# A change to a kernel

A Trainium2 kernel in Tile. Each change is traced through the code before it is run; then its result is given, and at the end why.

## The inputs

From the reference program:

~~~python
D_MODEL = 1024
BATCH = 1
SEQ = 128
DEPTH = 1
DEC_BATCH = 1
DEC_SEQ = 2048
PAST_LEN = 128
GRID_W = 64
W_BR = 512
N_BRANCH = 3
H_A = 4
DK = 128
DV = 128
CONV_K = 3
DELTA_CHUNK = 64
G_B = 4
CH_B = W_BR // G_B
CHUNK_B = 128
G_C = 4
CH_C = W_BR // G_C
N_IN = 3 * W_BR + 4 * H_A + 6 * W_BR + N_BRANCH * D_MODEL
EPS = 1e-6
kernel_name = 'hybrid_delta_sgu_fourier_flow_step'
_drawn_inputs = setup_inputs
def setup_inputs(seed: int = 0) -> dict:
    key = jax.random.key(seed)
    ks = jax.random.split(key, 24)
    nrm = lambda k, s: jax.random.normal(k, s, jnp.float32)
    dt = jnp.exp(jax.random.uniform(ks[8], (DEPTH, 2, H_A), jnp.float32) * (np.log(0.1) - np.log(0.001)) + np.log(0.001))
    return {
        'x_prompt': nrm(ks[0], (BATCH, SEQ, D_MODEL)),
        'x_sample': nrm(ks[1], (DEC_BATCH, DEC_SEQ, D_MODEL)),
        'state_delta': 0.5 * nrm(ks[2], (DEC_BATCH, DEPTH, 2, H_A, DK, DV)),
        'c': nrm(ks[3], (DEC_BATCH, D_MODEL)),
        'c_ctx': nrm(ks[4], (D_MODEL,)),
        'ln_g': 1.0 + 0.05 * nrm(ks[5], (DEPTH, D_MODEL)),
        'w_ada': 0.5 * D_MODEL ** -0.5 * nrm(ks[6], (DEPTH, D_MODEL, 3 * D_MODEL)),
        'b_ada': 0.02 * nrm(ks[7], (DEPTH, 3 * D_MODEL)),
        'w_in': D_MODEL ** -0.5 * nrm(ks[9], (DEPTH, D_MODEL, N_IN)),
        'conv_w': CONV_K ** -0.5 * nrm(ks[10], (DEPTH, CONV_K, 3 * W_BR)),
        'a_log': jnp.log(jax.random.uniform(ks[11], (DEPTH, 2, H_A), jnp.float32, 1.0, 16.0)),
        'dt_bias': dt + jnp.log(-jnp.expm1(-dt)),
        'o_norm_g': 1.0 + 0.05 * nrm(ks[12], (DEPTH, DV)),
        'sgu_norm_g': 1.0 + 0.05 * nrm(ks[13], (DEPTH, W_BR)),
        'w_spatial': CHUNK_B ** -0.5 * nrm(ks[14], (DEPTH, G_B, CHUNK_B, CHUNK_B)),
        'b_spatial': 1.0 + 0.02 * nrm(ks[15], (DEPTH, G_B, CHUNK_B)),
        'w_branch': W_BR ** -0.5 * nrm(ks[16], (DEPTH, N_BRANCH, W_BR, D_MODEL)),
        'w_out': D_MODEL ** -0.5 * nrm(ks[17], (DEPTH, D_MODEL, D_MODEL)),
        'final_g': 1.0 + 0.05 * nrm(ks[18], (D_MODEL,)),
    }
def setup_inputs(seed=0):
    import zlib
    import numpy as np
    out = dict(_drawn_inputs(seed))
    spreads = {}
    factors = {'state_delta': 4.312, 'o_norm_g': 8.0, 'sgu_norm_g': 8.0, 'b_spatial': 8.0}
    for name, (base, spread) in spreads.items():
        noise = np.random.default_rng([zlib.crc32(name.encode()), seed]).standard_normal(out[name].shape)
        drawn = base * np.exp(spread * noise) if base else spread * noise
        out[name] = __import__('jax').numpy.asarray(drawn.astype(out[name].dtype))
    for name, factor in factors.items():
        out[name] = (out[name] * factor).astype(out[name].dtype)
    return out
~~~

## The kernel

This version passes the check below. Parts that the changes do not touch are left out, as marked.

~~~python
import math
from contextlib import ExitStack
import numpy as np
import concourse.bass as bass
import concourse.tile as tile
from concourse import mybir
from concourse._compat import with_exitstack
F32 = mybir.dt.float32
F16 = mybir.dt.float16
I32 = mybir.dt.int32
BF16 = mybir.dt.bfloat16
AF = mybir.ActivationFunctionType
# ... lines 13 to 16 left out
P = 128
# ... lines 18 to 34 left out
QUADS = [(0, 512, 512, 0), (1024, 1536, 512, 512), (2048, 2112, 64, 1024)]
# ... lines 36 to 50 left out
def _const_array():
# ... lines 52 to 71 left out
    for n_, (kind, k) in enumerate(planes):
# ... lines 73 to 86 left out
    def bd(ms):
        m = np.zeros((P, P))
        for n_, x in enumerate(ms):
# ... lines 90 to 96 left out
    c32 = np.ascontiguousarray(np.concatenate([out[n_] for n_, _ in _CONSTS], 1).astype(np.float32))
# ... lines 98 to 132 left out
class _W:
    pass
class _InTurn:
# ... lines 136 to 146 left out
    def queued(self):
        e = self.engine.engine
        newest = next((i for i in reversed(self.tc.nc.cur_bb.bb.instructions) if i.engine == e), None)
        return ExitStack() if newest is None else self.tc.issue_after(newest)
@with_exitstack
def hybrid_flow_kernel(ctx: ExitStack, tc: tile.TileContext, x_prompt, x_sample, state_delta, c, c_ctx, w_ada,
# ... lines 153 to 158 left out
    def nm(s):
        uid[0] += 1
        return f"{s}_{uid[0]}"
    def pool(stack, name, bufs, **kw):
        return stack.enter_context(tc.tile_pool(name=name, bufs=bufs, **kw))
    def sb(pl, shape, tag, dt=F32, bufs=None):
        kw = {} if bufs is None else {"bufs": bufs}
        return pl.tile(list(shape), dt, tag=tag, name=nm(tag), **kw)
    cp = pool(ctx, "cp", 1)
    xnp = pool(ctx, "xnp", 1)
    wp = pool(ctx, "wp", 2)
    drp = pool(ctx, "drp", 1, space=DRAM)
    ps_mm = pool(ctx, "ps_mm", 3, space=PSUM)
# ... lines 172 to 174 left out
    ep = pool(ctx, "ep", 2)
# ... lines 176 to 214 left out
        n_ = t.shape[-1] // 4
# ... lines 216 to 230 left out
        st = sb(wp, [P, nkt, cols], "wst" if cols == P else tag + "st", bufs=2 if cols == P else 1)
# ... lines 232 to 234 left out
    def converting(w, st, nkt, cols=P, hi=None, lo=None, tag="w", bufs=5, nth=0):
# ... lines 236 to 252 left out
        if isx is None:
            w.own = inv
# ... lines 255 to 259 left out
    def convert(st, nkt, *args, **kw):
        w = _W()
        for _ in converting(w, st, nkt, *args, **kw):
            pass
# ... lines 264 to 266 left out
    def gemm_T(ps, w, c0, rh, rl, nkt=KT, start=True, stop=True):
        for k in range(nkt):
# ... lines 269 to 271 left out
            if k % 2:
                pace.part(rh.shape[-1] / 400)
# ... lines 274 to 283 left out
    for i, (n_, g) in enumerate(_blocks()):
        if n_ == C_G:
            break
        wlist.append((w_blk[i], KT, "z" if n_ == C_ZA else "v" if n_ == C_V else "w", 4))
        if n_ >= C_G:
            n_ = (n_ - C_G) // D
            wlist.append((w_brb[n_, g], 4, "b", 2, n_ * KT + g))
# ... lines 291 to 293 left out
    def read_next(p_=None):
        if p_ is not None:
            st = sb(p_, [P, D], "ab", bufs=7).rearrange("p (k c) -> p k c", k=KT)
            load(st, wlist[len(wread)][0].rearrange("p (k c) -> p k c", k=KT))
            wread.append(st)
        elif len(wread) < min(len(wdone) - len(wsteps) + 2, len(wlist)):
            src, nkt, tag, bufs = wlist[len(wread)][0:4]
            wread.append(read_w(src, nkt))
    def begin():
# ... lines 303 to 307 left out
        wdone.append(_W())
        wsteps.append(converting(wdone[i], wread[i], wlist[i][1], tag=wlist[i][2], bufs=wlist[i][3], nth=(wlist[i] + (0,))[4]))
        return True
    def weight_step():
# ... lines 312 to 315 left out
        if wsteps or begin():
            if next(wsteps[0], 1):
                wsteps.pop(0)
                wlate[0] = 2
    def fetch(upto):
        goal[0] = max(goal[0], min(upto, len(wlist)))
# ... lines 322 to 332 left out
    class Pace:
        def __init__(self):
            self.gen, self.acc, self.quota, self.fine, self.given = None, 0.0, 1.0, False, 0.0
        def start(self, gen, quota):
            self.gen, self.acc, self.quota = gen, 0.0, quota
# ... lines 338 to 345 left out
        def steps(self, us):
            self.acc += us
            while self.gen is not None and self.acc >= self.quota:
                self.acc -= self.quota
                if next(self.gen, 0) == 0:
                    self.gen = None
        def drain(self):
            while self.gen is not None:
                if next(self.gen, 0) == 0:
                    self.gen = None
    pace = Pace()
# ... lines 357 to 364 left out
    convw = lambda j, ct: pc[:, 8 + j * 12 + ct:8 + j * 12 + ct + 1]
# ... lines 366 to 374 left out
    def ada_sum(acc, st, ks, fresh=True):
        for i, k in enumerate(ks):
# ... lines 377 to 385 left out
    def row_blocks(t0, tn):
        xs = []
        for j in range(tn // P):
            xs.append(sb(p0p, [P, D], "ab", bufs=7))
# ... lines 390 to 399 left out
        n_ = xss.shape[-1]
# ... lines 401 to 404 left out
        n_ = rs.shape[-1]
# ... lines 406 to 454 left out
        out, n_ = (ms, 4) if i else (sh, 6)
# ... lines 456 to 468 left out
    p_ = block_pair(0)
# ... lines 470 to 472 left out
    adr = row_copy(p_)
# ... lines 474 to 479 left out
    p_ = block_pair(2)
# ... lines 481 to 485 left out
    adr = row_copy(p_)
# ... lines 487 to 492 left out
    p_ = block_pair(4)
    fetch(2)
    while begin():
        pass
    step0, step1 = [lambda w_=w_: next(w_, 0) for w_ in wsteps[:2]]
    step0()
    adr = row_copy(p_)
# ... lines 500 to 507 left out
    p_ = block_pair(8)
# ... lines 509 to 511 left out
    adr = row_copy(p_)
# ... lines 513 to 515 left out
    p_ = block_pair(10)
# ... lines 517 to 520 left out
    adr = row_copy(p_)
# ... lines 522 to 546 left out
    def silu_za(ti, gs, mid=None):
        t0, tn = TBS[ti]
# ... lines 549 to 554 left out
        for i, phase in enumerate(phases):
# ... lines 556 to 562 left out
    def finish(ti, gs, pss):
        t0, tn = TBS[ti]
        for g, ps in zip(gs, pss):
            sg = sb(ep, [P, tn], "sg", bufs=4)
            A.activation(sg, ps, AF.Sigmoid, scale=zaw[g].inv)
            V.scalar_tensor_tensor(sg, ps, zaw[g].inv, sg, ALU.mult, ALU.mult)
            if szlate:
                SY.dma_start(*szlate.pop())
            szlate.append((szD[g, :, t0:t0 + tn], sg))
# ... lines 572 to 578 left out
    for ti, (t0, tn) in enumerate(TBS):
# ... lines 580 to 591 left out
        for k in range(KT):
            x, hi, _ = part_of(k)
# ... lines 594 to 597 left out
            if ti == 0 and k == 1:
                for w in wdone[:2]:
                    V.tensor_mul(w.inv, w.own, isx)
            if k == 3 and late is not None:
                finish(*late)
        if ti == 0:
            fetch(4)
            while begin():
                pass
            two = wsteps[:]
            for w in two:
                next(w)
            zaw.extend(wdone[:4])
            wnext[0] = 4
            for k in range(KT):
                if k == 3:
                    for w in two:
                        next(w)
                if k < 6:
                    low(k)
            def others():
                for w in two:
                    next(w)
                low(6)
                low(7)
                for w in two:
                    next(w, 0)
# ... lines 625 to 664 left out
    SY.dma_start(*szlate.pop())
# ... lines 666 to 684 left out
    v4.extend(sb(v4p, [P, 4, KT, P], n_, F16) for n_ in ("v4hi", "v4lo"))
    a1 = ExitStack()
    a1p = pool(a1, "a1p", 2)
    def decays():
# ... lines 689 to 707 left out
        blob = sb(dq, [P, 2, WB], "tok").rearrange("p d x -> p (d x)")
# ... lines 709 to 712 left out
        dtb = sb(a1p, [P, 2, H], "dtb", bufs=1)
        al = sb(a1p, [P, 2, H], "al", bufs=1)
# ... lines 715 to 748 left out
        V.tensor_scalar(flat(neg), flat(eg), -1.0 / FS, None, ALU.mult)
        yield 1
        gamR = dram("gamR", [2, NCH * H, P])
        for d in range(2):
            pt = bank(ps_d, [HN, P])
            PE.transpose(pt, flat(gam)[:, d * HN:(d + 1) * HN], ident)
            gr = sb(a1p, [HN, P], "gr", bufs=1)
            V.tensor_copy(gr, pt)
            SY.dma_start(gamR[d], gr)
        negs = cst[:, _COFF["neg_f"][0]:_COFF["neg_b"][1]].rearrange("p (d o i) -> p d o i", d=2, o=1).to_broadcast([P, 2, H, P])
        def rows_of(t):
            if t % 5 in (0, 1):
                row = sb(dq, [P, 2, WB], "dc", bufs=2)
            elif t % 5 == 2:
                row = sb(dq, [P, 1024], "E").rearrange("p (d x) -> p d x", d=2)
            else:
                if t % 5 == 3:
                    xb[0] = sb(dq, [P, 2048], "XB")
                row = xb[0][:, (t % 5 - 3) * 1024:(t % 5 - 2) * 1024].rearrange("p (d x) -> p d x", d=2)
            row = row.rearrange("p d (h i) -> p d h i", h=H)
            for d in range(2):
                SY.dma_start(row[:, d], gamR[d, t * H:(t + 1) * H, :].rearrange("h (o i) -> o h i", o=1).to_broadcast([P, H, P]))
            return row
        def flush(t, row):
            A.activation(row, row, AF.Exp)
            A.dma_start(decD[t], row.rearrange("p d h i -> p d (h i)"))
        xb = [None]
        ready = [rows_of(t) for t in range(3)]
        yield 1
        last = None
        for t in range(NCH):
            if t + 3 < NCH:
                ready.append(rows_of(t + 3))
            row = ready[t]
            g4 = gam[:, :, t, :].rearrange("p d (h o) -> p d h o", o=1).to_broadcast([P, 2, H, P])
            V.tensor_tensor(row, row, g4, ALU.subtract)
            V.tensor_tensor(row, row, negs, ALU.min)
            yield 1
            if last is not None:
                flush(*last)
            last = (t, row)
            yield 1
        flush(*last)
        yield 1
    def as_pair(hi, lo, src, s):
        made = A.activation(hi, src, AF.Copy, scale=s)
        V.scalar_tensor_tensor(lo, src, s, hi, ALU.mult, ALU.subtract)
        return made
    x2 = (xh, xl)
    sD = [dram(f"s{p_}", [P, 4, 2, 4, cn], F16) for p_, (_, _, cn, _) in enumerate(QUADS)]
    tD = dram("tw", [4, P, 4, 2 * 4 * P], F16)
# ... lines 800 to 810 stand in the diff
                V.tensor_tensor(f22, f21, f22, ALU.add)
                G.tensor_tensor(f21, f11, f21, ALU.subtract)
                yield 1
# ... lines 814 to 828 stand in the diff
            raw = sb(a1p, [P, LP], "raw")
            G.memset(raw[:, 0:1], 0.0)
            G.memset(raw[:, NS + 1:NS + 3], 0.0)
            G.memset(raw[:, LP - 1:LP], 0.0)
            for t0, tn in TBS:
                flip[0] ^= 1
                ps = bank(ps_d if flip[0] else ps_mm, [P, tn])
                gemm_T(ps, w, 0, xh[:, :, t0:t0 + tn], xl[:, :, t0:t0 + tn])
                o = t0 + 1 if t0 < NS else t0 + 3
# ... lines 838 to 847 stand in the diff
            V.scalar_tensor_tensor(y, raw[:, 2:LP], convw(2, ct), y, ALU.mult, ALU.add)
            for c0 in range(0, LP - 2, CQ):
                c1 = min(c0 + CQ, LP - 2)
                A.activation(raw[:, 1 + c0:1 + c1], y[:, c0:c1], AF.Sigmoid)
                G.tensor_tensor(y[:, c0:c1], y[:, c0:c1], raw[:, 1 + c0:1 + c1], ALU.mult)
            G.dma_start(qkvD[ct], y)
            if ct < 4 or ct > 7:
                A.activation(raw[:, 1:LP - 1], y, AF.Square, accum_out=vqs[:, ct:ct + 1])
    wsn = sb(ep, [P, WB], "st", bufs=3).rearrange("p (g q) -> p g q", g=4)
# ... lines 857 to 864 stand in the diff
    kvD = [dram(f"kv{t}", [P, 2, WB]) for t in range(NCH)]
    nD = [[dram(f"n{d}_{t}", [P, 2, WB], F16) for t in range(NCH)] for d in range(2)]
    qkD = [[dram(f"qk{d}_{t}", [P, 2, WB], F16) for t in range(NCH)] for d in range(2)]
    ofD = [dram(f"of{t}", [P, WB]) for t in range(NCH)]
    obD = [dram(f"br{n}", [4, P, NTOK]) for n in range(3)]
    oss = [sb(cp, [P, 20], f"oss{n}") for n in range(3)]
    GROUPS = [[16], list(range(0, 4)), list(range(4, 8)), list(range(8, 12)), list(range(12, 16))]
    ndD = [dram(f"nd{g}", [2, len(ts), H, P, 32]) for g, ts in enumerate(GROUPS)]
    eD = [dram(f"ei{g}", [2, 32, len(ts), H * 512], F16) for g, ts in enumerate(GROUPS)]
    hs = lambda h: slice(h * P, (h + 1) * P)
    def chunk_off(t):
        return t * P if t < 16 else NS + 2
    def bc(col, n):
        return col.rearrange("p (h o) -> p h o", o=1).to_broadcast([P, H, n])
    d2 = pool(dl, "dqc", 1, side="right")
    def rows(part, t):
        x = sb(d2, [P, H, P], "kq" if part else "qr", bufs=3 if part else 2)
        SY.dma_start(x, qkvD[part * 4:part * 4 + 4, :, chunk_off(t):chunk_off(t) + P].rearrange("h p t -> p h t"))
        return x
    owed = []
    def late(pairs=(), made=None):
        while owed and (made is None or len(owed) > 1):
            with tc.issue_after((made or owed[-1][1]).ins):
                for dst, src in owed.pop(0)[0]:
                    A.dma_start(dst, src)
        if made is not None:
            owed.append((list(pairs), made))
            with tc.issue_after(made.ins):
                if extra:
                    A.dma_start(*extra.pop(0))
    extra = []
    def prep(g, ci, t, nxt, held):
        tok = sb(dq, [P, 2, WB], "tok")
        ss = sb(dq, [P, 2, H], "ss2", bufs=2)
        cur = dict(held)
        def turned(part):
            ps = bank(ps_d, [P, WB])
            for h in range(H):
                PE.transpose(ps[:, hs(h)], cur[part][:, h, :], ident)
            return ps
        def norm(ps, i):
            sq = sb(dq, [P, WB], "sq")
            for h in range(H):
                A.activation(sq[:, hs(h)], ps[:, hs(h)], AF.Square, accum_out=ss[:, i, h:h + 1])
            V.tensor_scalar(ss[:, i, :], ss[:, i, :], EPS, None, ALU.add)
            G.tensor_tensor(ss[:, i, :], ss[:, i, :], mhalf.to_broadcast([P, H]), ALU.pow)
        def more(key, make):
            if nxt is not None:
                held[key] = make()
        more(1, lambda: rows(1, nxt))
# ... lines 915 to 923 left out
        qr = cur[0].rearrange("p h x -> p (h x)")
# ... lines 925 to 938 left out
        dc = cur["dc"]
# ... lines 940 to 970 left out
        dc = sb(dq, [P, 2, WB], "dc", bufs=2)
        SY.dma_start(dc, decD[t])
        return dc
    def base_inverse(g):
# ... lines 975 to 978 left out
        E = sb(dq, [P, 1024], "E")
# ... lines 980 to 985 left out
        for _ in range(8):
# ... lines 987 to 1018 left out
    def level(d, t):
# ... lines 1020 to 1024 left out
        b0 = a0 = d
        if len(wide) < 2:
            wide.append([zeroed(2 * H * P, f"R16{k}"), zeroed(2 * H * 64, f"T16{k}"), d])
# ... lines 1028 to 1042 left out
        first, second = slice(64 * a0, 64 * a0 + 64), slice(64 - 64 * a0, 128 - 64 * a0)
        for i in range(3):
# ... lines 1045 to 1047 left out
            src = nD[d][t].rearrange("(a b m) l x -> m a b l x", a=2, b=2)[:, :, b0, i // 2]
            i0 = 32 * (1 - b0)
            for a in range(2):
                SY.dma_start(N3[gi, a, 0:WB - 96], src[:, a, i0 + 64 * a:i0 + 64 * a + WB - 96])
        n_ = sb(dq, [P, 2, WB], "sn", F16, bufs=2)
# ... lines 1053 to 1055 left out
        for h in range(H):
            for a in range(2):
                mm(ps[:, h, a], Nf[:, a * WB + h * P:a * WB + h * P + P], ES[:, h, 2 * a + b0, 0, wT])
# ... lines 1059 to 1062 left out
        for b in range(2):
            G.tensor_copy(T16[rows(a0, b), :, :, b], ES[0:32, :, 2 * a0 + b, :, wT])
# ... lines 1065 to 1070 left out
        for h in range(H):
            c0 = h * 512 + (2 * a0 + 1 - b0) * 128 + wR * 32
            mm(ps2[:, h], Ef[:, c0:c0 + P], Qf[:, h * 64 + a0 * 32:h * 64 + a0 * 32 + 32])
        for h in range(H):
            mm(ps1[:, h], Qf[:, h * 64:h * 64 + P], ES[:, h, 1 - b0::2, 0, wR])
# ... lines 1076 to 1079 left out
        negated(*[T16[rows(a0, 1 - b0), :, l, b0] for l in range(2)], ps2[0:32])
        for a in (1 - a0, a0):
            negated(*[R16[rows(a, b0), :, l, 2 * a + 1 - b0] for l in range(2)], ps1[32 * a:32 * a + 32, :, a, :])
# ... lines 1083 to 1095 left out
        half = slice(2 - 2 * a0, 4 - 2 * a0)
# ... lines 1097 to 1126 left out
    def scan():
        order = [(d, s_, t) for d in range(2) for s_, t in enumerate([16] + (list(range(16)) if d == 0 else list(range(15, -1, -1))))]
# ... lines 1129 to 1143 left out
        R = next(lev)
        for _ in range(14):
            yield 1
        for i in range(3):
            with tc.issue_after(newest[0].ins):
                next(lev)
            if i == 1:
                nlev = level(*order[1][::2])
                R2 = next(nlev)
            for _ in range(3):
                yield 1
        att = iter(())
        for i_, (d, s_, t) in enumerate(order):
# ... lines 1157 to 1173 left out
            next(lev, None)
            yield 1
            next(att, None)
            yield 1
            next(lev, None)
            yield 1
            next(nlev, None)
            yield 1
            next(att, None)
# ... lines 1183 to 1196 left out
            next(nlev, None)
            later = level(*order[i_ + 2][::2]) if i_ < 32 else iter(())
            R3 = next(later, None)
            yield 1
            next(att, None)
# ... lines 1202 to 1213 left out
                    st = sb(dq, [P, WB], "of")
# ... lines 1215 to 1222 left out
            next(nlev, None)
# ... lines 1224 to 1227 left out
            for _ in att:
                pass
# ... lines 1230 to 1232 left out
        for _ in att:
            yield 1
    def finish(t, o):
        of = sb(dq, [P, WB], "of")
# ... lines 1237 to 1250 left out
        A.activation(of, o, AF.Square, accum_out=oss[0][:, t:t + 1])
# ... lines 1252 to 1254 left out
        s0 = sb(dq, [P, 2, WB], "tok")
# ... lines 1256 to 1258 left out
        A.activation(sb(dq, [P, 1024], "E"), s0.rearrange("p d x -> p (d x)"), AF.Square, scale=math.sqrt(8.0), accum_out=vqs[:, 4:5])
# ... lines 1260 to 1271 left out
    def delta():
        nonlocal dq
        seq = [(g, ci, t) for g, ts in enumerate(GROUPS) for ci, t in enumerate(ts)]
        held = {1: rows(1, 16), 2: rows(2, 16), 0: rows(0, 16), "dc": decay_rows(16)}
        yield from bounds()
        base = iter(())
        for i_, (g, ci, t) in enumerate(seq):
# ... lines 1279 to 1283 left out
            for n_, _ in enumerate(prep(g, ci, t, seq[i_ + 1][2] if i_ < 16 else None, held)):
                yield 1
                if next(base, 0):
# ... lines 1287 to 1293 left out
        for _ in base_inverse(4):
# ... lines 1295 to 1301 left out
        pace.quota, pace.fine = SCAN, True
# ... lines 1303 to 1305 left out
    pace.start(delta(), QUOTA)
    def silu_unit(ti, w, out_scale=None):
        t0, tn = TBS[ti]
        ps = bank(ps_mm, [P, tn])
        gemm_T(ps, w, 0, xh[:, :, t0:t0 + tn], xl[:, :, t0:t0 + tn])
        sg = sb(ep, [P, tn], "sg", bufs=4)
        with tc.high_priority():
            A.activation(sg, ps, AF.Sigmoid, scale=w.inv)
        with tc.high_priority():
            V.scalar_tensor_tensor(sg, ps, w.inv if out_scale is None else out_scale, sg, ALU.mult, ALU.mult)
        return sg
    def gate_unit(n, g, ti, w, src, sg=None, out_scale=None):
        t0, tn = TBS[ti]
        own = sg is None
        if own:
            sg = silu_unit(ti, w, out_scale)
        o = sb(ep, [P, tn], "st", bufs=3)
        G.tensor_tensor(o, sg, src, ALU.mult)
        A.activation(sg, o, AF.Square, accum_out=oss[n][:, g * 5 + ti:g * 5 + ti + 1])
        G.dma_start(obD[n][g, :, t0:t0 + tn], o)
        pace.tick(tn / 100 if own else 0.2)
# ... lines 1327 to 1343 left out
    vinv = sb(ep, [P, 4], "vinv", bufs=1)
    for i in range(4):
        V.tensor_copy(vinv[:, i:i + 1], vw[i].inv)
    def spatial(t, vn):
# ... lines 1348 to 1353 left out
        vout.append((t, vs))
    def vstore(made):
        t, vs = vout.pop(0)
# ... lines 1357 to 1359 left out
    for t in range(NCH):
# ... lines 1361 to 1366 left out
        vn = sb(ep, [P, WB], "sg", bufs=4).rearrange("p (i c) -> p i c", i=4)
# ... lines 1368 to 1370 left out
        v2 = sb(ep, [P, WB], "st", bufs=3).bitcast(F16).rearrange("p (l x) -> p l x", l=2)
# ... lines 1372 to 1384 left out
        pace.tick(5.2)
# ... lines 1386 to 1393 left out
    for t0, tn in TBS:
        SY.dma_start(vnext[:, t0:t0 + tn], vsD[0][:, t0:t0 + tn])
    for g in range(4):
# ... lines 1397 to 1401 left out
        for ti, (t0, tn) in enumerate(TBS):
# ... lines 1403 to 1407 left out
            pace.tick(tn / 100)
# ... lines 1409 to 1412 left out
    for n_, (a, b) in _COFF.items():
# ... lines 1414 to 1424 left out
    for g in range(4):
        xw, zw = getw(2, 2)
        for gh in range(1):
# ... lines 1428 to 1445 left out
            for q in range(0, NCH, 4):
                qn = min(4, NCH - q)
                ps = bank(ps_mm, [P, qn, P])
                for i in range(qn):
                    t = q + i
                    gemm_N(ps[:, i, :], xh[:, :, t * P:(t + 1) * P], xl[:, :, t * P:(t + 1) * P], xw, 0, P)
                    pace.part(1.5)
# ... lines 1453 to 1458 left out
                pace.tick(1.5 * qn)
# ... lines 1460 to 1490 left out
            for q4 in range(5):
                if q4 < 3:
                    fronts.append(silu_unit(q4, zw, zs))
                    pace.tick(4.0)
                nx = rows_in(q4) if q4 < 4 else None
                if held is not None:
                    rows_out(q4 - 1, held)
                    pace.tick(2.5)
# ... lines 1499 to 1504 left out
            for ti, (t0, tn) in enumerate(TBS):
# ... lines 1506 to 1512 left out
    bwp.append(pool(mr_, "bwp", 1))
# ... lines 1514 to 1516 left out
    def branch_scale(n, cols):
        ss = sb(ep, [P, 1], "bss2")
        V.tensor_reduce(ss, oss[n][:, 0:cols], AX.X, ALU.add)
        V.tensor_copy(bsums[:, n:n + 1], ss)
        return scales(ss, ep, "bsc")
    def branch_block(n, s, t0, tn):
        def loaded(g):
            st = sb(ep, [P, tn], "st", bufs=3)
            SY.dma_start(st, obD[n][g, :, t0:t0 + tn])
            return st
        sts = [loaded(g) for g in range(3)]
        yield
        for g in range(4):
            if g == 1:
                sts.append(loaded(3))
            st = sts[g]
# ... lines 1533 to 1535 left out
    def merge(n, first, inv, each=None, then=None, step=None):
        steps, sinv = iter(()), None
        for db in range(KT):
            gw, bw = getw(2, 2)
            binv = sb(ep, [P, 2], "binv")
# ... lines 1541 to 1546 left out
            for h0, hn, tbs in HALVES:
# ... lines 1548 to 1550 left out
                for t0, tn in tbs:
                    if first and db == 0:
                        for tb in TBS[0:2] if t0 == 0 else TBS[TBS.index((t0, tn)) + 1:][:1]:
                            for _ in branch_block(n, s1_, *tb):
                                pass
                    ps = bank(ps_mm, [P, tn])
                    gemm_T(ps, gw, 0, xh[:, :, t0:t0 + tn], xl[:, :, t0:t0 + tn])
                    sg = sb(ep, [P, tn], "sg", bufs=4)
                    with tc.high_priority():
                        gated_[0] = A.activation(sg, ps, AF.Sigmoid, scale=gw.inv)
# ... lines 1561 to 1563 left out
                    if first:
                        with tc.high_priority():
                            V.scalar_tensor_tensor(mr, ps, binv[:, 1:2], sg, ALU.mult, ALU.mult)
                    else:
                        with tc.high_priority():
                            V.scalar_tensor_tensor(sg, ps, binv[:, 1:2], sg, ALU.mult, ALU.mult)
                        G.tensor_tensor(mr, mr, sg, ALU.add)
# ... lines 1571 to 1573 left out
                    pace.tick(tn * MT)
                    if sinv is not None:
                        for _ in steps:
                            pass
                        steps = branch_block(then[0], s_, t0, tn)
                        next(steps, 0)
                (SY if first else G).dma_start(mD[db][:, h0:h0 + hn], mrow)
        for _ in steps:
            pass
        return sinv
    gateD = dram("gate", [2, D])
    def gate_rows():
        for blk in range(4):
# ... lines 1587 to 1589 left out
                st = sb(wp, [P, 4, 256], "wst", bufs=2)
                SY.dma_start(st, w_ada_[k0 * P:(k0 + 4) * P, cs].rearrange("(k p) c -> p k c", p=P))
                yield from ada_sum(acc, st, range(k0, k0 + 4), k0 == 0)
            gr = sb(ep, [P, 512], "st", bufs=3)[0:2, 0:256]
            SY.dma_start(gr, b_ada_[None, cs].to_broadcast([2, 256]))
            ps = bank(ps_x, [2, 256])
            for g in range(2):
                mm(ps, sel[:, g, :], acc[:, g, :], g == 0, g == 1)
            V.tensor_add(gr, ps, gr)
            SY.dma_start(gateD[:, blk * 256:(blk + 1) * 256], gr)
    gates = gate_rows()
    def out_w():
        for j in range(4):
            sts = [sb(wop, [P, KT, P], "osts") for _ in range(2)]
            for st, i in zip(sts, (j, j + 4)):
                SY.dma_start(st, w_outb[i].rearrange("p (k c) -> p k c", c=P))
            yield 1
            yield 1
            ss = sb(wop, [P, 2], "oss2")
            for i in range(2):
                with tc.issue_after(gated_[0].ins):
                    A.activation(sb(wop, [P, KT, P], "slot", F16), sts[i], AF.Square, accum_out=ss[:, i:i + 1])
                yield 1
            sb16 = sb(wop, [P, 1], "oss2b", BF16)
            V.tensor_add(sb16, ss[:, 0:1], ss[:, 1:2])
            s, inv = scales(None, wop, "osc", sb16)
            for i in (j, j + 4):
                V.tensor_copy(winv[:, i:i + 1], inv)
            yield 1
            def put(dst, src):
                slot = sb(wop, [P, 2, 4, P], "slot", F16)
                as_pair(slot[:, 0], slot[:, 1], src, s)
                SY.dma_start(dst, slot.rearrange("p l k c -> p l (k c)"))
            for i in range(2):
                for q in range(2):
                    put(woD[j + 4 * i, :, :, q * 512:(q + 1) * 512], sts[i][:, halves[q]])
                    yield 1
            b11, b21, b12, b22 = [st[:, q] for st in sts for q in halves]
            for q, out, x, y in ((0, b11, b12, b11), (2, b12, b22, b12), (1, b22, b22, b11), (3, b21, b21, b22)):
                G.tensor_tensor(out, x, y, ALU.subtract)
                yield 1
                put(tD[q, :, j, :].rearrange("p (l x) -> p l x", l=2), out)
    weights_out = out_w()
    s1_, inv_ = branch_scale(1, 20)
    inv_ = merge(1, True, inv_, then=(2, 20), step=lambda db: next(weights_out, 0) if 0 < db < 6 else 0)
    def finish_delta(db):
        if db == KT - 1:
            pace.drain()
            queued[0] = True
            cs_.close()
            last_.append(pool(last_s, "last", 1, side="right"))
# ... lines 1641 to 1646 stand in the diff
        for j in (1, 2, 3) if i is None else (i,):
            with tc.issue_after(taken.pop()) if taken else ExitStack():
                for q_ in (p_, 2) if p_ else (p_,):
                    cn = QUADS[q_][2]
# ... lines 1651 to 1657 stand in the diff
        if db > 3 and db < KT - 1:
            next(weights_out, 0)
            next(weights_out, 0)
        if 1 < db and early:
            i = early.pop(0)
            st = sb(ep, [P, 512], "st", bufs=3)
            SY.dma_start(st, w_brb[0, i])
            with tc.issue_after(gated_[0].ins):
                A.activation(st, st, AF.Square, accum_out=bsums[:, 3 + i:4 + i])
    gscale = sb(cp, [P, 4 * 4], "gscale")
    ginv = sb(cp, [P, 4], "ginv")
    wgD = dram("wg", [4, 4, 2, P, KT * P], F16)
    wbD = dram("wb", [4, 2, 2, P, 4 * P], F16)
    w_gate = len(_blocks()) - KT
    class pair_weights:
        def __init__(self, i, again):
            self.gen = self.stored(i) if again else self.made(i)
            self.due = next(self.gen)
        def upto(self, u):
            while self.due is not None and self.due <= u:
                self.due = next(self.gen, None)
        def stored(self, i):
            pair = lambda: [sb(wp, [P, KT, P], n_, F16, bufs=4) for n_ in ("whi", "wlo")]
            self.inv = ginv[:, i:i + 1]
            yield 1
            self.branch = [[sb(wq_[0], [P, 4, P], n2, F16, bufs=4) for n2 in ("bhi", "blo")] for _ in range(2)]
            for n_ in range(2):
                for l in range(2):
                    SY.dma_start(self.branch[n_][l], wbD[i, n_, l].rearrange("p (k c) -> p k c", c=P))
            for due, w_, names in ((3, 0, ("b11", "t2")), (5, 1, ("b21", "t3")), (8, 2, ("t1", "t4")), (10, 3, ("b22",))):
                yield due
                ts = pair()
                for l in range(2):
                    SY.dma_start(ts[l][:, 0:4 * len(names)], wgD[i, w_, l][:, 0:512 * len(names)].rearrange("p (k c) -> p k c", c=P))
                for n_, name in enumerate(names):
                    setattr(self, name, [t[:, 4 * n_:4 * n_ + 4] for t in ts])
        def made(self, i):
            yield 1
            js = (i, i + 4)
            sts = [sb(wp, [P, KT, P], "wst", bufs=2) for _ in js]
            for st, j in zip(sts, js):
                SY.dma_start(st, w_blk[w_gate + j].rearrange("p (k c) -> p k c", c=P))
            bst = sb(wq_[0], [P, 2, 4, P], "bst")
            for n_, j in enumerate(js):
                SY.dma_start(bst[:, n_], w_brb[0, j].rearrange("p (k c) -> p k c", c=P))
            t2 = sb(wq_[0], [P, 4, P], "wt2")
            t_ = gscale[:, 4 * i:4 * i + 4]
            self.inv = ginv[:, i:i + 1]
            s = t_[:, 1:2]
            yield 3
            ss = sb(wp, [P, 2], "wss2", bufs=2)
            for n_, st in enumerate(sts):
# ... lines 1710 to 1716 left out
            _, inv = exponents(ps, t_)
# ... lines 1718 to 1728 left out
            b11, b21, b12, b22 = [st[:, q] for st in sts for q in halves]
# ... lines 1730 to 1743 left out
            self.t1 = put(w2, 0, sts[0])
# ... lines 1745 to 1748 left out
            for n_, j in enumerate(js):
                b = [sb(wq_[0], [P, 4, P], n2, F16, bufs=4) for n2 in ("bhi", "blo")]
                as_pair(b[0], b[1], bst[:, n_], bs_[:, j:j + 1])
                self.branch.append(b)
# ... lines 1753 to 1758 left out
            for n_, b in enumerate(self.branch):
# ... lines 1760 to 1762 left out
    for _ in weights_out:
        pass
# ... lines 1765 to 1767 left out
    for p_, (_, b0, cn, _) in enumerate(QUADS):
        for l in range(2):
            SY.dma_start(x2[l][:, 0:4, b0:b0 + cn], sD[p_][:, 0, l])
# ... lines 1771 to 1777 left out
    def quarters(k, t0, m4, mr):
        turn_[0] ^= 1
        T7 = sevens[turn_[0]]
        S = tmp.rearrange("p (a n c) -> p a n c", a=2, n=4)
        x4, x8 = [m.rearrange("p (a s c) -> p a s c", a=2, s=2) for m in (m4, mr)]
        V.tensor_tensor(S[:, :, 0], x4[:, :, 1], x8[:, :, 1], ALU.add)
        G.tensor_tensor(S[:, :, 2], x4[:, :, 0], x4[:, :, 1], ALU.subtract)
        V.tensor_tensor(S[:, :, 1], S[:, :, 0], x4[:, :, 0], ALU.subtract)
        V.tensor_tensor(S[:, :, 3], x8[:, :, 0], S[:, :, 1], ALU.subtract)
        made = as_pair(T7[:, :, 0, 1:3], T7[:, :, 1, 1:3], x8, ms_s)
        with tc.issue_after(made.ins):
            as_pair(T7[:, :, 0, 0], T7[:, :, 1, 0], x4[:, :, 0], ms_s)
        for a in range(2):
            as_pair(T7[:, a, 0, 3:7], T7[:, a, 1, 3:7], S[:, a], ms_s)
        G.dma_start(paD[t0 // 256:t0 // 256 + 2, k].rearrange("a p x -> p a x"), T7.rearrange("p a l n c -> p a (l n c)"))
    turn_ = [0]
    msc = sb(cp, [P, 4], "msc4")
    b16 = sb(cp, [P, 27], "bsums16", BF16)
    V.tensor_copy(b16, bsums)
    ps = bank(ps_x, [P, 27])
    mm(ps, ones16, b16)
    V.tensor_copy(bsums, ps)
    V.tensor_reduce(msc[:, 0:3], bsums[:, 3:27].rearrange("p (n g) -> p n g", n=3), AX.X, ALU.max)
    V.tensor_mul(msc[:, 0:3], msc[:, 0:3], bsums[:, 0:3])
    V.tensor_reduce(msc[:, 3:4], msc[:, 0:3], AX.X, ALU.add)
    V.tensor_scalar(msc[:, 3:4], msc[:, 3:4], 3.0, None, ALU.mult)
    ms_s, ms_i = exponents(msc[:, 3:4], msc)
    def scale_gate(out, src, inv):
        k = inv.shape[-1]
        G.tensor_tensor(out.rearrange("p (k x) -> p k x", k=k), src.rearrange("p (k x) -> p k x", k=k),
                        inv.rearrange("p (k o) -> p k o", o=1).to_broadcast([P, k, P]), ALU.mult)
    gp, last_load = [], []
    bscale = sb(cp, [P, 4 * KT], "bscale")
    bs_, bi_ = exponents(bsums[:, 3:3 + KT], bscale)
    V.tensor_scalar(bi_, bi_, inv_, None, ALU.mult)
    def part(ps, w, r, fresh=True, nk=4):
        for k in range(nk):
            mm(ps, w[0][:, k, :], r[0][:, k, :], fresh and k == 0, False, not fresh)
            mm(ps, w[0][:, k, :], r[1][:, k, :], False, False, not fresh)
            mm(ps, w[1][:, k, :], r[0][:, k, :], False, k == nk - 1, not fresh)
    def total(out, ps, other):
        with tc.high_priority():
            V.tensor_tensor(out, ps, other, ALU.add)
    def sigmoid(out, src, w):
        with tc.high_priority():
            A.activation(out, src, AF.Sigmoid, scale=w.inv)
    def last_merge(i, p_, w, after, ending):
        a0, b0, cn, _ = QUADS[p_]
        a, b = slice(a0, a0 + cn), slice(b0, b0 + cn)
        js = (i, i + 4)
        mr = [sb(orp, [P, 2 * cn], "mr", bufs=4) for _ in js]
        for t, j in zip(mr, js):
            SY.dma_start(t, mD[j][:, a0:a0 + 2 * cn])
        tokens = lambda k, ts: [x[:, k:k + 4, ts] for x in x2]
        small = p_ == 1
        if small:
            c0, d0, cs, _ = QUADS[2]
            c, d = slice(c0, c0 + cs), slice(d0, d0 + cs)
            pm = sb(orp, [P, 2, 2 * cs], "pm")
            for n_, j in enumerate(js):
                SY.dma_start(pm[:, n_], mD[j][:, c0:c0 + 2 * cs])
# ... lines 1839 to 1844 stand in the diff
            part(ps, w_, [sums[sum_, p_][:, l] for l in range(2)] if sum_ else tokens(*ts[0]), fresh)
            if small:
                part(p7[:, n_], w_, [sums[sum_, 2][:, l] for l in range(2)] if sum_ else tokens(*ts[1]))
            step()
        def gated(n_, ts, c_):
            ps = bank(ps_d, [P, cn])
            part(ps, w.branch[n_], [o16[:, l, :, ts] for l in range(2)])
            with tc.high_priority():
                V.scalar_tensor_tensor(c_, ps, bi_[:, js[n_]:js[n_] + 1], c_, ALU.mult, ALU.mult)
            m_ = mr[n_][:, ts.start - a0:ts.stop - a0]
            G.tensor_tensor(m_, m_, c_, ALU.add)
            step()
            return m_
        if not small:
            c = d = None
        R = bank(ps_mm, [P, cn])
        multiply(R, w.b11, ((0, a), (0, c)), True, 0)
        p1 = sb(ep, [P, cn], "sg", bufs=4)
        with tc.high_priority():
            A.copy(p1, R)
        Y = bank(ps_mm, [P, cn])
        multiply(Y, w.t2, None, True, 1, 1)
        u2 = sb(ep, [P, cn], "st", bufs=3)
        total(u2, Y, p1)
        multiply(R, w.b21, ((4, a), (4, c)), False, 2)
        c11 = sb(ep, [P, cn], "sg", bufs=4)
        sigmoid(c11, R, w)
        multiply(Y, w.t3, None, False, 3, 2)
        u3 = sb(ep, [P, cn], "st", bufs=3)
        total(u3, Y, p1)
        X = bank(ps_mm, [P, cn])
        multiply(X, w.t1, ((0, b), (0, d)), True, 4)
        total(u3, X, u3)
        sigmoid(u3, u3, w)
        m1a = gated(0, a, c11)
        multiply(Y, w.t4, ((4, b), (4, d)), False, 5)
        total(p1, Y, p1)
        sigmoid(p1, p1, w)
        m2b = gated(1, b, u3)
        multiply(X, w.b22, None, False, 6, 3)
        total(u2, X, u2)
        sigmoid(u2, u2, w)
        if ending:
            ending()
        m1b = gated(0, b, p1)
        quarters(i, b0, m1b, m2b)
        if small:
            q_ = sb(ep, [P, 7, cs], "sg", bufs=4)
            r_ = sb(ep, [P, 4, cs], "st", bufs=3)
            A.copy(q_.rearrange("p n c -> p (n c)"), p7.rearrange("p n c -> p (n c)"))
            for out, x, y in ((r_[:, 0], 0, 2), (q_[:, 1], 0, 1), (q_[:, 3], 1, 3), (r_[:, 1], 3, 5), (r_[:, 3], 3, 4), (q_[:, 4], 1, 4),
                              (r_[:, 2], 4, 6)):
# ... lines 1897 to 1903 stand in the diff
                part(ps[:, n_], w.branch[n_], [o16[:, l, :, c0:c0 + 2 * cs] for l in range(2)])
            for n_ in range(2):
                g_ = r_[:, 2 * n_:2 * n_ + 2].rearrange("p n c -> p (n c)")
                V.scalar_tensor_tensor(g_, ps[:, n_], bi_[:, js[n_]:js[n_] + 1], g_, ALU.mult, ALU.mult)
                G.tensor_tensor(pm[:, n_], pm[:, n_], g_, ALU.add)
                SY.dma_start(mD[js[n_]][:, c0:c0 + 2 * cs], pm[:, n_])
    whi, wlo = [x[:, :, 1024:2048].rearrange("p i (k c) -> p i k c", c=P) for x in x2]
# ... lines 1911 to 1917 stand in the diff
        t0 = (1024, 0)[i % 3]
        return o16[:, :, :, t0:t0 + 7 * P].rearrange("p l k (n c) -> p k l n c", c=P)
    def in_turn(dst, src):
        with tc.issue_after(last_load[0].ins):
            last_load[0] = SY.dma_start(dst, src)
    firsts = [8, 10, 12, 14, 0, 2, 4, 6]
    ready = []
    def next_pair(load=SY.dma_start):
        i = len(ready)
        if i < len(firsts):
            ready.append(own(i))
            for l in range(2):
                load(ready[i][:, :, l].rearrange("p k n c -> p k (n c)"), paD[firsts[i] // 2, :, :, l * 7 * P:(l + 1) * 7 * P].rearrange("k p x -> p k x"))
    tw = {q: x[:, k0:k0 + 4, 0:1024].rearrange("p j (l k c) -> p j l k c", l=2, k=4) for q, x, k0 in ((1, xh, 0), (2, xh, 4), (0, xl, 0), (3, xl, 4))}
    def sums_of(q):
        in_turn(tw[q].rearrange("p j l k c -> p j (l k c)"), tD[q])
    def gates_in():
        gp.extend(sb(wp, [P, D], "wst", bufs=2)[:, 0:n_] for n_ in (512, D))
        last_load.append(SY.dma_start(gp[0], gateD[1:2, 0:512].to_broadcast([P, 512])))
# ... lines 1937 to 1947 stand in the diff
            if 3 < n_ < 7:
                next(gates, 0)
            if n_ == 7 and u == 0:
                gates_in()
            if n_ == 7 and u in (4, 6):
                for q in ((1, 0), (2, 3))[u == 6]:
                    sums_of(q)
        last_merge(i, p_, cur, after, None)
        if nxt is not None:
            nxt.upto(99)
        cur = nxt
        if n_ == 3:
            for l, w_ in enumerate((x2)):
                SY.dma_start(w_[:, :, 1024:2048], woD[:, :, l, :].rearrange("i p x -> p i x"))
            mt = sb(orp, [P, KT, P], "mr", bufs=4)
            SY.dma_start(mt, mD[:, :, NS:NTOK].rearrange("k p t -> p k t"))
            as_pair(p16[0], p16[1], mt, ms_s)
            V.tensor_scalar(winv, winv, ms_i, None, ALU.mult)
        if n_ == 4:
            next_pair()
# ... lines 1968 to 1973 stand in the diff
    op = pool(ctx, "op", 2)
    room = sb(opa, [P, 8 * D + 512], "room")
    gb, fg = gp[1], sb(op, [P, D], "fg", bufs=1)
    left, right = slice(0, 512), slice(512, D)
    gp_right, x_right = [sb(opa, [P, 512], n_) for n_ in ("gpr", "xr")]
    x_left = room[:, 8 * D:8 * D + 512]
    nth = [0]
    def two_rows(t, load=SY.dma_start):
        nth[0] ^= 1
        xr, hh = [[room[:, (4 * i + 2 * nth[0] + j) * D:(4 * i + 2 * nth[0] + j + 1) * D] for j in range(2)] for i in range(2)]
        for j in range(2):
            load(xr[j], xrows((t + j) * P, P))
        return xr, hh
    def rows_done(t, hh, xr):
        ss2 = sb(op, [P, 1], "hss")
        A.activation(xr, hh, AF.Square, accum_out=ss2)
        rsqrt(ss2, ss2, 1.0 / D, 1)
        V.scalar_tensor_tensor(hh, hh, ss2, fg, ALU.mult, ALU.mult)
        SY.dma_start(y_sample[0, t * P:(t + 1) * P], hh)
    def product(ps, pa, n_, w, fresh):
        hi, lo = [pa[:, :, l, n_] for l in range(2)]
        for k in range(4):
            mm(ps, hi[:, k, :], w(0, k), fresh and k == 0, False, not fresh)
            mm(ps, hi[:, k, :], w(1, k), False, False, not fresh)
            mm(ps, lo[:, k, :], w(0, k), False, k == 3, not fresh)
    def quarter(k0, c0, n_=512):
        return lambda l, k: (whi, wlo)[l][:, c0 // P:(c0 + n_) // P, k0 + k, :]
    def summed(q):
        return lambda l, k: tw[q][:, :, l, k, :]
    odd_pair, summed_ = [0], [None]
    def two_tiles(t, pa, xr, hh, end):
        pl = ps_d if odd_pair[0] else ps_mm
        odd_pair[0] ^= 1
        a, Y, X = [bank(pl, [P, 512]) for _ in range(3)]
        p1 = sb(ep, [P, 512], "sg", bufs=4)
        u2, u3 = [sb(ep, [P, 512], "st", bufs=3) for _ in range(2)]
        def gated(j, cs):
            G.tensor_tensor(hh[j][:, cs], hh[j][:, cs], gb[:, cs], ALU.mult)
            G.tensor_tensor(hh[j][:, cs], hh[j][:, cs], xr[j][:, cs], ALU.add)
        def total(out, ps, other):
            with tc.high_priority():
                V.tensor_tensor(out, ps, other, ALU.add)
        product(a, pa, 0, quarter(0, 0), True)
        with tc.high_priority():
            A.copy(p1, a)
        product(Y, pa, 4, summed(1), True)
        total(u2, Y, p1)
        product(a, pa, 1, quarter(4, 0), False)
        with tc.high_priority():
            V.tensor_tensor(hh[0][:, left], a, gb[:, left], ALU.mult)
# ... lines 2024 to 2096 left out
    def prompt_right():
        cols = slice(0, 384), slice(384, 512)
        end = []
        for cs in cols:
            end.append(bank(ps_mm, [P, cs.stop - cs.start]))
# ... lines 2102 to 2127 left out
    for i, t in enumerate(firsts):
# ... lines 2129 to 2146 left out
def kernel(**inputs):
# ... lines 2148 to 2155 left out
    for name in _INS + ["consts", "consts16"]:
        a = fixed[name] if name in fixed else _np.ascontiguousarray(inputs[name])
        arrays[f"in_{name}_dram"] = a
        args.append(nc.dram_tensor(f"in_{name}_dram", a.shape, _mybir.dt.from_np(a.dtype), kind="ExternalInput").ap())
    for i, (shape, dtype) in enumerate(_OUTS):
        dt = _mybir.dt.from_np(_np.dtype(dtype))
        args.append(nc.dram_tensor(f"out_{i}_dram", shape, dt, kind="ExternalOutput").ap())
# ... lines 2163 to 2166 left out
~~~

## The check

Each version is built for the chip and then run in the instruction-level simulator with its race detector on. The run must end, and the outputs must be finite and agree with the reference within bounds. A version can fail by a data race, a semaphore race, a deadlock, NaN or inf, wrong values, a read of memory that it has not written, or a refusal by the build. The simulator fills memory that was never written with NaN and refuses most reads of bytes that still belong to an earlier tile. Tile gives a tile its slot at its first write; tiles of one tag take their slots in the order in which the code first writes them, while other ready work may be reordered; a deadlock over slots is found when the kernel is built.

## Change 1, to the kernel above

~~~diff
--- before.py
+++ after.py
@@ -800,11 +800,13 @@
     woD = dram("wo", [KT, P, 2, KT * P], F16)
     winv = sb(cp, [P, KT], "winv8")
     halves = slice(0, 4), slice(4, 8)
-    def token_sums():
-        for p_, (a0, b0, cn, _) in enumerate(QUADS):
+    def token_sums(*which):
+        for p_ in which:
+            a0, b0, cn, _ = QUADS[p_]
             a, b = slice(a0, a0 + cn), slice(b0, b0 + cn)
             for k in range(4):
-                f11, f12, f21, f22 = [sb(ep, [P, cn], "sg", bufs=4) for _ in range(4)]
+                own, sg, st_ = (ep, "sg", "st") if cn == 512 else (a1p, "sgs", "sts")
+                f11, f12, f21, f22 = [sb(own, [P, cn], sg, bufs=4) for _ in range(4)]
                 for on, f, kk, ts in ((G, f21, k, b), (V, f11, k, a), (G, f22, k + 4, b), (G, f12, k + 4, a)):
                     on.tensor_tensor(f, xh[:, kk, ts], xl[:, kk, ts], ALU.add)
                 yield 1
@@ -814,15 +816,14 @@
                 V.tensor_tensor(f11, f22, f11, ALU.subtract)
                 V.tensor_tensor(f12, f12, f11, ALU.subtract)
                 for i, f in enumerate((f22, f11, f21, f12)):
-                    st = sb(ep, [P, 2, cn], "st", F16, bufs=3)
+                    st = sb(own, [P, 2, cn], st_, F16, bufs=3)
                     A.copy(st[:, 0], f)
                     (V if i % 2 else G).tensor_tensor(st[:, 1], f, st[:, 0], ALU.subtract)
                     SY.dma_start(sD[p_][:, i, :, k, :], st)
                     yield 1
-    beside = token_sums()
+    beside, small_sums = token_sums(1, 0), token_sums(2)
     flip = [0]
-    pace.start(decays(), 3.2)
-    halfway = [0]
+    pace.start(decays(), 6.0)
     for ct in range(12):
         w = getw(1, 2 if ct < 6 else min(4, 15 - ct))
         for half in range(1):
@@ -838,10 +839,10 @@
                 with tc.high_priority():
                     A.activation(raw[:, o:o + tn], ps, AF.Copy, scale=w.inv)
                 pace.tick(tn / 100)
-                if tn == 512:
-                    halfway[0] ^= 1
-                    for _ in range(1 + halfway[0]):
-                        next(beside, 0)
+                if ct:
+                    next(beside if tn == 512 else small_sums, 0)
+                    if tn < 512:
+                        next(small_sums if ct > 4 else beside, 0)
             y = sb(a1p, [P, LP - 2], "cy")
             A.activation(y, raw[:, 0:LP - 2], AF.Copy, scale=convw(0, ct))
             V.scalar_tensor_tensor(y, raw[:, 1:LP - 1], convw(1, ct), y, ALU.mult, ALU.add)
@@ -857,8 +858,9 @@
     with tc.issue_after(behind.ins):
         SY.dma_start(wsn, w_spatial[0].rearrange("g p q -> p g q"))
     pace.drain()
-    for _ in beside:
-        pass
+    for sums_left in (beside, small_sums):
+        for _ in sums_left:
+            pass
     a1.close()
     kTD = [dram(f"kT{t}", [P, 2, WB], F16) for t in range(NCH)]
     qTD = [dram(f"qT{t}", [P, 2, WB], F16) for t in range(NCH)]
@@ -1641,6 +1643,7 @@
             wq_.append(pool(last_s, "wq", 1, side="right"))
             sums_in(1)
             cur.append(pair_weights(0, False))
+            cur[0].upto(1)
     last_s, last_, wq_, cur = ExitStack(), [], [], []
     taken, sums = [], {}
     def sums_in(p_, i=None):
@@ -1651,7 +1654,7 @@
                     sums[j, q_] = sb(last_[0], [P, 2, 4, cn], f"ts{j}{cn}", F16)
                     SY.dma_start(sums[j, q_], sD[q_][:, j])
     early = list(range(KT))
-    due_ = [9, 6, 5, 4, 3, 1]
+    due_ = [9, 7, 6, 5, 4, 3]
     def norm_step(db):
         if db == KT - 1:
             cur[0].upto(due_.pop())
@@ -1839,6 +1842,8 @@
             p7 = bank(ps_x, [P, 7, cs])
         unit = [0]
         def step():
+            if unit[0] == 2 and held_back:
+                held_back.pop()()
             after(unit[0])
             unit[0] += 1
         def multiply(ps, w_, ts, fresh, n_, sum_=None):
@@ -1897,7 +1902,7 @@
                 G.tensor_tensor(out, q_[:, x], q_[:, y], ALU.add)
             sigmoid(r_.rearrange("p n c -> p (n c)"), r_.rearrange("p n c -> p (n c)"), w)
         m2a = gated(1, a, u2)
-        quarters(i, a0, m1a, m2a)
+        held_back.append(lambda: quarters(i, a0, m1a, m2a))
         if small:
             ps = bank(ps_x, [P, 2, 2 * cs])
             for n_ in range(2):
@@ -1911,7 +1916,7 @@
     p16 = [x[:, :, NS:NTOK] for x in x2]
     order = [(1, i) for i in range(4)] + [(0, i) for i in range(4)]
     cur = cur[0]
-    cur.upto(99)
+    cur.upto(9)
     def own(i):
         if i % 3 == 2:
             return operands(opa, "pa")
@@ -1937,11 +1942,14 @@
         scale_gate(gp[0], gp[0], winv[:, 0:4])
         SY.dma_start(gp[1], gateD[0:1, :].to_broadcast([P, D]))
         scale_gate(gp[1], gp[1], winv)
+    held_back = []
     for n_, (p_, i) in enumerate(order):
         nxt = pair_weights(order[n_ + 1][1], n_ > 2) if n_ < 7 else None
         def after(u):
             if nxt is not None:
                 nxt.upto(u)
+            if n_ == 0 and u == 3:
+                cur.upto(99)
             if n_ == 3 and u in (1, 3, 8):
                 taken.append(newest[0].ins)
                 sums_in(0, {1: 1, 3: 2, 8: 3}[u])
@@ -1968,6 +1976,8 @@
         if n_ == 6:
             for _ in gates:
                 pass
+        if n_ == 7:
+            held_back.pop()()
     ms_.close()
     last_s.close()
     opa = pool(ctx, "opa", 1)
~~~

### Trace

1. The hunks in order:
   - `token_sums(*which)` takes quadrant indices. For `cn == 64` it uses new tags `sgs` (4 slots) and `sts` (3 slots) in `a1p`, and keeps `sg`/`st` in `ep` for 512.
   - Two generators, `token_sums(1, 0)` and `token_sums(2)`, replace one. The quota of `decays()` goes from 3.2 to 6.0.
   - Both generators advance only from `ct = 1`, and both are drained before `a1.close()`.
   - `finish_delta` adds `cur[0].upto(1)`, and `due_` starts at 3.
   - `step()` runs a held-back `quarters` at unit 2, and `last_merge` appends its second `quarters` to `held_back`.
   - `cur.upto(99)` becomes `cur.upto(9)`, with `cur.upto(99)` at `n_ == 0, u == 3`. A final `held_back.pop()()` comes at `n_ == 7`.

2. Token sums, trip counts. One k does one yield after the adds, one after the two combines and four stores with a yield each, so 6 yields. `beside` has 2 x 4 x 6 = 48 and `small_sums` has 24. TBS gives four 512 tiles and a small one per `ct`. For `ct` 1 to 11, `beside` gets 44 advances, plus 4 from `ct` 1 to 4 on the small tile, so 48. `small_sums` gets 11 plus 7 for `ct` 5 to 11, so 18. The last k of quadrant 2 is left for the drain, and `for sums_left in (beside, small_sums)` supplies it. All of `sD[0..2]` is written for k = 0..3 and i = 0..3.

3. Does interleaving two generators tangle the slots? The 512 generator takes four `sg` and then `st` one at a time; the small one takes `sgs` and `sts`. No tile of one generator waits behind a tile of the other under the same tag. `wsn` takes an `st` slot before the drain, but the 48 advances have already emitted every 512-wide store, so no `st` write of `beside` follows it. The small remainder uses `sts`. This suspicion closes on the count.

4. Space: `sgs` is 64 x 4 x 4 = 1024 bytes and `sts` is 2 x 64 x 2 x 3 = 768 bytes per partition, in a pool that closes afterwards. Growth is under 2 KiB. The total cannot be formed from the printed lines.

5. Engines: G, V and A touch only SBUF tiles here, with the dtypes they had before. The Trainium skill (GPSIMD Engine Reference) warns that consecutive Pool instructions are no barrier between cores, but each element operation stays on its own partitions, and the tile dependencies are tracked besides.

6. `decays()` at 6.0: the ticks sum to 12 x 21.76 = 261, about 43 advances. `pace.drain()` would run any rest before `a1.close()`, so `decD` is complete in the trace before `decay_rows(16)`. Slower pacing loses no write.

7. `cur[0].upto(1)` in `finish_delta`: the constructor stops at `yield 1` with `due = 1`. `upto(1)` then runs the loads into two `wst` tiles and `bst`, and halts at `yield 3`. `wq_.append(...)` stands before it, so `wq_[0]` exists. The sources `w_blk` and `w_brb` are inputs. `due_.pop()` now gives 3, 4, 5, 6, 7, 9. The list still has six entries, so the number of pops it allows is unchanged.

8. `held_back`, data: the lambda reads `i, a0, m1a, m2a`, which are locals of that call of `last_merge`, so a later call does not rebind them. Call 0 finds the list empty and appends. Call 1 pops at unit 2 and appends at its end. Call 7 pops entry 6 and appends its own, and the loop pops that before `ms_.close()`. The list never holds two, and eight `quarters(i, a0, ...)` are emitted in all. `held_back = []` is bound before the first call.

9. `held_back`, slots of `mr` (4 slots): in a middle trip, call 2 holds two and call 1's two are held until unit 2 of call 2. Call 3 then needs two, and call 1's are released by work already emitted. After call 3, `mt` is also an `mr` tile. Call 3's pair C, D stays held, and `mt` takes one of call 2's slots, A.
   Call 4 then writes two: the first takes B. The second takes A after `as_pair(p16[0], p16[1], mt, ms_s)`, or C after the held `quarters`. Is there a cycle in the second case? That `quarters` needs `tmp`, a `T7` and call 3's tiles, none of which depends on call 4's `mr`. The V and A work traced before it in call 4 (`p1`, `u2` and the first V work of `gates`) does not read `mr` either. It can proceed, even were engines kept in trace order.

10. Readers of `paD`: `quarters(3, 1024, ...)` writes `paD[4:6, 3]` and is now emitted in call 4 at unit 2. The first load is `next_pair()` at `n_ == 4`, after `last_merge` returns, and reads `paD[4]`. The write is traced first, so the DRAM dependency covers it. Rows of `a0 = 0` go to `paD[0:2]`, and the last is emitted at `n_ == 7`. The alternation of `sevens` stays strict.

11. `cur.upto(9)`: what is used before `u == 3`? `b11`, `t2`, `b21` and `t3` are read at units 0 to 3, and `w.inv` after unit 2. `self.inv` is set in stage 1. `t1`, `t4` and `b22` belong to units 4, 6 and 8, and `branch` to 5 and later. `after(3)` runs `cur.upto(99)` inside the unit 3 step, before `w.t1` is evaluated. The yields of `made` are left out. An unmade `b21` or `t3` would need a due above 9.

12. Interleaving with `nxt`: `nxt.upto(1)` and `nxt.upto(3)` are traced before `cur`'s remainder. `nxt` needs the `wst` slots and `bst`, which that remainder may still read. Is that a deadlock? The loads wait for slots while `cur`'s remainder depends on nothing from `nxt`, so ready work can pass them. A cycle would need an order edge or a shared tag placing `nxt`'s stage 3 before `cur`'s reads. `_InTurn` and `queued[0] = True` hint at such edges for some engine, but their lines and lines 1710 to 1716 are left out. No printed line closes the cycle.

13. Weighing: the token sums, the held-back quarters and the `paD` loads close on printed lines. The riskiest new place is `cur`'s remainder, which may still read `wst`/`bst`, with `nxt`'s tiles traced ahead of it. It is held by the release waiting for all accessors and by the scheduler taking ready work. The deferred `m1a, m2a` reads are closed by the 4 `mr` slots and the pop at unit 2. A slot deadlock there is the main residual risk; the forecast is a pass.

Verdict before the run: it passes the check (chance of passing: 69 in 100).

### Result

The version passed the check. It also gave the right result on a Trainium2 chip.

## Why change 1 passed

A near version deadlocked:

~~~text
DeadlockException: Deadlock detected!
Tile sg_282_2102 (needed by I-2104, InstTensorTensor from kernel.py::810) is waiting for a slot of tag 'sg' of pool 'ep' (bufs=4); all of that tag's slots are held by sg_265_2004, sg_266_2005, sg_267_2006, sg_268_2007.
Tile E_823_6095 (needed by I-6309, InstMemset from kernel.py::991) is waiting for a slot of tag 'E' of pool 'dqa' (bufs=1); all of that tag's slots are held by E_614_4692.
Tile dc_646_4894 (needed by I-4895, InstDMACopy from kernel.py::973) is waiting for a slot of tag 'dc' of pool 'dqa' (bufs=2); all of that tag's slots are held by dc_549_4352, dc_602_4645.
[cut]
~~~

From that version to this one:

~~~diff
--- before.py
+++ after.py
@@ -806,5 +806,6 @@
             a, b = slice(a0, a0 + cn), slice(b0, b0 + cn)
             for k in range(4):
-                f11, f12, f21, f22 = [sb(ep, [P, cn], "sg", bufs=4) for _ in range(4)]
+                own, sg, st_ = (ep, "sg", "st") if cn == 512 else (a1p, "sgs", "sts")
+                f11, f12, f21, f22 = [sb(own, [P, cn], sg, bufs=4) for _ in range(4)]
                 for on, f, kk, ts in ((G, f21, k, b), (V, f11, k, a), (G, f22, k + 4, b), (G, f12, k + 4, a)):
                     on.tensor_tensor(f, xh[:, kk, ts], xl[:, kk, ts], ALU.add)
@@ -816,5 +817,5 @@
                 V.tensor_tensor(f12, f12, f11, ALU.subtract)
                 for i, f in enumerate((f22, f11, f21, f12)):
-                    st = sb(ep, [P, 2, cn], "st", F16, bufs=3)
+                    st = sb(own, [P, 2, cn], st_, F16, bufs=3)
                     A.copy(st[:, 0], f)
                     (V if i % 2 else G).tensor_tensor(st[:, 1], f, st[:, 0], ALU.subtract)
~~~

The most breakable place is the pair of generators that now run side by side. In the loop over `ct`, `beside` is stopped at a `yield` between any two of its steps while `small_sums` advances, so each can stand with four `f11, f12, f21, f22` tiles live.

In the near version both drew from tag `sg` of `ep` with `bufs=4`. The removed lines show that, and the message shows the tag full: `sg_282_2102`, needed by an `InstTensorTensor` at the adds, waits while `sg_265_2004` to `sg_268_2007`, four consecutive tiles, hold every slot. Likely those four are the suspended set of one generator. Its remaining reads come later in the code than the other's first writes; likely they wait there for an `st` slot or behind queued work, since `st` was shared too. The message does not print that last link.

The line that keeps this version right is `own, sg, st_ = (ep, "sg", "st") if cn == 512 else (a1p, "sgs", "sts")`, with both `sb(own, ...)` calls. A set of quadrant 2 now never competes with a 512-wide set. The `E` and `dc` waits in the message are likely downstream, as the differing lines do not touch those tags. The rule, one tag's slots taken in the code's order of first writes, comes from the stated check; the full set of holders comes from the message.

The trace in hindsight. The forecast was right. Step 3 decided it: it asked whether the interleaved generators tangle slots and closed on the separate tags. Its count also holds: 44 + 4 = 48 advances for `beside`, 11 + 7 = 18 for `small_sums`, 6 left for the drain.

Step 12 did not name a printed closing line; `_InTurn` and the bodies of `made` are left out, and the pass settles that doubt. Step 11 also rested on left-out yields, step 4 on a total that cannot be formed. Step 13 ranked step 12's possible reads above the `sg`/`st` sharing that the near run shows to be the fragile place.

To carry over. When one generator that takes several slots of a tag is split into two advanced in turn, check whether both can be suspended holding that tag's slots, and whether `bufs` covers both sets or the tags are separate.
